# A change to a kernel

A Trainium2 kernel in raw Bass. Each change is traced through the code before it is run; then its result is given, and at the end why.

## The inputs

From the reference program:

~~~python
D_MODEL = 1024
BATCH = 1
SEQ = 256
DEPTH = 2
CHUNK = 64
Q_BLOCK = 128
N_MIXERS = 3
EPS = 1e-6
RET_HEADS = 4
RET_DK = D_MODEL
RET_DV = 2 * D_MODEL
RET_HK = RET_DK // RET_HEADS
RET_HV = RET_DV // RET_HEADS
RET_IN = 2 * RET_DK + 2 * RET_DV
ROPE_BASE = 10000.0
FOX_HEADS = 16
FOX_HD = 64
FOX_W = FOX_HEADS * FOX_HD
FOX_IN = 4 * FOX_W + FOX_HEADS
FOX_FORGET_BIAS = 2.0
GLA_HEADS = 4
GLA_DK = D_MODEL // 2
GLA_DV = D_MODEL
GLA_HK = GLA_DK // GLA_HEADS
GLA_HV = GLA_DV // GLA_HEADS
GLA_RANK = 16
GLA_TAU = 16.0
GLA_IN = 2 * GLA_DK + 2 * GLA_DV + GLA_RANK
MAX_POS_OFFSET = 100000
DEPTH_2 = 1
ATTN_WIDTH = D_MODEL // 2
ATTN_HEADS = 8
ATTN_HEAD_DIM = ATTN_WIDTH // ATTN_HEADS
DILATED_PAIRS = ((128, 1), (512, 4), (2048, 16))
ATTN_BLOCK = 128
ROPE_THETA = 10000.0
HGRN_WIDTH = D_MODEL - ATTN_WIDTH
HGRN_EXPAND = 128
HGRN_HEADS = HGRN_WIDTH // HGRN_EXPAND
HGRN_CHUNK = 16
MIX_WIDTH = ATTN_WIDTH + HGRN_WIDTH
NORM_EPS = 1e-6
_drawn_inputs = setup_inputs
def setup_inputs(seed=0):
    out = dict(first_inputs(seed))
    for name, value in second_inputs(seed + 1).items():
        if name != "x":
            out[name + "_2"] = value
    return out
def setup_inputs(seed=0):
    import zlib
    import numpy as np
    out = dict(_drawn_inputs(seed))
    spreads = {}
    factors = {'norm_g': 4.666,
     'fox_b_f': 3.889,
     'fox_q_gain': 8.0,
     'fox_k_gain': 8.0,
     'final_g': 4.754,
     'norm1_w_2': 4.29,
     'hgrn_norm_w_2': 6.869,
     'norm2_w_2': 4.286,
     'final_norm_w_2': 2.716}
    for name, (base, spread) in spreads.items():
        noise = np.random.default_rng([zlib.crc32(name.encode()), seed]).standard_normal(out[name].shape)
        drawn = base * np.exp(spread * noise) if base else spread * noise
        out[name] = __import__('jax').numpy.asarray(drawn.astype(out[name].dtype))
    for name, factor in factors.items():
        out[name] = (out[name] * factor).astype(out[name].dtype)
    return out
~~~

## The kernel

This version passes the check below. Parts that the changes do not touch are left out, as marked.

~~~python
from contextlib import ExitStack
import concourse.bass as bass
import numpy as np
from concourse import mybir
P = 128
D = 1024
S = 256
EPS = 1e-6
FF = 2816
NEG = -1.0e30
F32 = mybir.dt.float32
F32R = mybir.dt.float32r
BF16 = mybir.dt.bfloat16
I32 = mybir.dt.int32
U32 = mybir.dt.uint32
# ... lines 16 to 22 stand in the diff
    t = np.zeros((P, C_END), np.float32)
    i = np.arange(P)
    row, col = i[:, None], i[None, :]
    t[:, C_ID:C_ID + 128] = row == col
    t[:, C_TRI:C_TRI + 128] = row <= col
    half = np.arange(128, dtype=np.float32)
    t[:, C_INV:C_INV + 128] = np.power(np.float32(10000.0), -half / np.float32(128))[None, :]
    t[:, C_MD:C_MD + 128] = np.where(col <= row, 0.0, NEG)
    dist = 128 + row - col
    count = (dist <= 128).astype(np.float32) + (dist % 4 == 0) + (dist % 16 == 0)
    t[:, C_MO:C_MO + 128] = np.where(count > 0, 0.0, NEG)
    near = row - col
    own = np.where(near >= 0, 1.0 + (near % 4 == 0) + (near % 16 == 0), 0.0)
    t[:, C_CT:C_CT + 128] = own.T
    t[:, C_CT + 128:C_CT + 256] = count.T
    t[:, C_CT + 256:C_CT + 384] = own.T
    inv = np.power(np.float32(10000.0), -np.arange(32, dtype=np.float32) / np.float32(32))
    ang = (np.arange(S, dtype=np.float32)[:, None] * inv[None, :]).astype(np.float64)
    for m in range(2):
        t[:, C_CS + 32 * m:C_CS + 32 * m + 32] = np.cos(ang[128 * m:128 * m + 128])
        t[:, C_CS + 64 + 32 * m:C_CS + 96 + 32 * m] = np.sin(ang[128 * m:128 * m + 128])
    j, q = np.arange(P)[:, None], np.arange(S)[None, :]
    for h in range(4):
        lg = np.log1p(-np.exp2(-5.0 - h))
        dec = np.exp(lg * np.abs(q - j)) * (q // 64 >= j // 64) / 16.0
        t[:, C_DEC + 384 * h:C_DEC + 384 * h + 256] = dec
        t[:, C_DEC + 384 * h + 256:C_DEC + 384 * h + 384] = dec[:, 0:128]
# ... lines 50 to 61 left out
class Once:
    def __init__(self, eng):
        self.eng, self.passed = eng, {}
    def wait_ge(self, sem, n):
        if n > self.passed.get(id(sem), 0):
            self.passed[id(sem)] = n
            self.eng.wait_ge(sem, n)
NR, NH, UW = 8, 3, 1024
def rows_of(W, c0, w, k0, nk):
    return W[k0 * P:(k0 + nk) * P, c0:c0 + w].rearrange("(k p) n -> p k n", p=P)
def weight_stream(mod_w, W0, ret_w_out, W1, fox_w_out, W2, w_out2, WG, w_down):
    def chunk(W, c0):
        return [("w", [(rows_of(W, c0, 512, k, 2), 0)], 512) for k in range(0, 8, 2)]
    def outer(W, nk, columns=(0, 1)):
        ks = list(range(0, nk, 2))
        front = [("w", [(rows_of(W, 512 * c, 512, k, 2), 0)], 512) for k in ks[:-2] for c in columns]
        return front + [("w", [(rows_of(W, c, 512, k, 2), 0)], 512) for c in (0, 512) for k in ks[-2:]]
    def mod(layer, k, c0):
        return ("mod", [(rows_of(mod_w[layer], c0, D, k, 1), 0)], D, layer, k, c0)
# ... lines 81 to 85 left out
    for c0 in (4096 + 512, 2048 + 1024, 4096 + 1024, 2048 + 1536, 4096 + 1536):
        main += chunk(W0, c0)
    main += outer(ret_w_out, 16, (1, 0))
    mods = [mod(1, k, c0) for k in range(8) for c0 in (0, D)] + [mod(0, k, 2 * D) for k in range(8)]
    after = {}
    for j in range(24):
        after.setdefault(j * 15 // 8, []).append(mods[j])
    for n, u in enumerate(main):
        out += [u, *after.get(n, [])]
    fox = [u for c in range(8) for u in chunk(W1, 512 * c)]
    for n, u in enumerate(fox):
# ... lines 97 to 104 left out
    out += outer(w_out2, 8, (1, 0))
    for c in range(5):
        out += chunk(WG, 512 * c) + chunk(WG, FF + 512 * c)
# ... lines 108 to 118 stand in the diff
        out += [("logits", i)] * (i < n) + [("flip", i - 1)] * (1 <= i <= n) + [("values", i - 2)] * (i >= 2)
    return out
SPLIT_ORDER = [0, 2, 1, 3, 4, 5, 6, 7, 8, 9, 10, 11]
SUMMED = [(0,), (1,), (2, 3), (4, 5), (6, 7)]
def program(nc, x_in, c_in, pos_in, mod_w, mod_b, norm_g, ret_w_in, ret_w_out, fox_w_in, fox_b_f,
            fox_q_gain, fox_k_gain, fox_w_out, final_g, norm1_w, w_in2, lb_logits, hgrn_nw, w_out2,
            norm2_w, w_gate_up, w_down, final_nw, consts, out):
    with ExitStack() as ctx:
        def sb(name, shape, dt=F32):
            return ctx.enter_context(nc.sbuf_tensor(name, shape, dt))
        sig = Signals(lambda name: ctx.enter_context(nc.semaphore(name)))
# ... lines 130 to 137 left out
        head = sb("head", [P, C_DEC])
        idf = head[:, C_ID:C_ID + 128]
        tri = head[:, C_TRI:C_TRI + 128]
        invf = head[:, C_INV:C_INV + 128]
        ones = sb("ones", [P, P])
        idb = sb("idb", [P, P], BF16)
        mdb = sb("mdb", [P, 2, P], BF16)
# ... lines 145 to 150 left out
        st = sb("st", [P, 80])
# ... lines 152 to 162 left out
        T = [ctx.enter_context(nc.psum_tensor(f"T{i}", [P, 512], F32)) for i in range(4)]
        Z = G + T
# ... lines 165 to 192 left out
        qF = region(0, 4096).rearrange("p (h n) -> p h n", h=16)
        kF = region(4096, 4096).rearrange("p (h n) -> p h n", h=16)
        va = region(8192, 2080).rearrange("p (m h n) -> p m h n", m=2, h=16)
        aug = region(10272, 1056).rearrange("p (r h n) -> p r h n", r=2, h=8)
        sqt = region(11328, 512)
        PBf = region(11840, 1024).rearrange("p (r n) -> p r n", r=2)
        PTf = region(12864, 1024).rearrange("p (r n) -> p r n", r=2)
        zT = PTf[0:16, 0, 0:S]
# ... lines 201 to 213 left out
        mix = xn1
        qA = gate[:, 1, :].rearrange("p (b n) -> p b n", b=4)
        kA = region(11264, 1024).rearrange("p (b n) -> p b n", b=4)
        vaw = region(12288, 1040).rearrange("p (m h n) -> p m h n", m=2, h=8)
        PBw = fg.rearrange("p (r n) -> p r n", r=2)
        PTw = gate[:, 0, :].rearrange("p (r n) -> p r n", r=2)
        csb = head[:, C_CS:C_CS + 128].rearrange("p (f m n) -> p f m n", f=2, m=2)
        cT = head[:, C_CT:C_CT + 384]
# ... lines 222 to 226 left out
        item_of = [n for n, it in enumerate(items) if it[0] == "w"]
        unit_of = {n: u for u, n in enumerate(item_of)}
        NARROW = next(n for n, it in enumerate(items) if it[0] == "f")
        landed, total = {}, [0] * NR
        for n, it in enumerate(items):
            total[n % NR] += 16 * len(it[1])
            landed[n] = total[n % NR]
        def last_of(*fits):
            return max(n for n, it in enumerate(items) if it[0] == "mod" and it[3:4] + it[5:6] in fits)
        SS1 = last_of((1, 0), (1, D))
# ... lines 237 to 244 stand in the diff
            return raw[:, n % NR, 0:nk * w]
        block = ctx.enter_context(nc.Block())
        @block.tensor
        def _(e):
            on_ = Once(e)
            ring = [None] * 4
            held = set()
# ... lines 252 to 255 left out
            def bank(name, sem, n, hold=False):
                while at[0] % 4 in held:
                    at[0] += 1
                i = at[0] % 4
                at[0] += 1
                if ring[i] is not None:
                    on_.wait_ge(*ring[i])
                ring[i] = (sem, n)
                bank_of[name] = i
                if hold:
                    held.add(i)
                return T[i]
            def products(u, m, accs, a0, first, last):
                on_.wait_ge(sig["used"], item_of[u] + 1)
                if first and accs[2] is not None:
                    on_.wait_ge(*accs[2][m])
                j = u % NH
                for k in range(2):
# ... lines 274 to 278 left out
                    e.matmul(o, ah, wh, start=first and k == 0, stop=False)
                    e.matmul(o, ah, wl, start=False, stop=False)
                    done = e.matmul(o, al, wh, start=False, stop=last and k == 1)
# ... lines 282 to 287 left out
            def unit(u, accs, a0, first, last):
                for m in range(2):
                    products(u, m, accs, a0, first, last)
            def freed(b, m, name, n):
                g_free[2 * b + m] = (sig[name], n)
            def transposes(t, tiles, name):
                for n, s in enumerate(tiles):
                    d = e.transpose(t[:, n * P:(n + 1) * P], s, idf)
                d.then_inc(sig[name], 1)
            on_.wait_ge(sig["c_in"], 16)
            on_.wait_ge(sig["id_in"], 16)
            t = bank("c", sig["cact"], 1)
# ... lines 300 to 304 left out
            t = bank("rows", sig["rows_read"], 3)
            e.transpose(t[:, 0:P], rows[:, :], idf).then_inc(sig["rows_turned"], 1)
            turns = [0]
            def x_turn(src, k0, m):
                n = turns[0]
                turns[0] += 1
                t = bank(("x", n), sig["x_act"], 2 * SPLIT_ORDER.index(n) + 2)
# ... lines 312 to 407 left out
            def left(tiles, slot, sem, n):
                on_.wait_ge(sig[sem], n)
# ... lines 410 to 462 left out
            for i, (c, m) in enumerate(((0, 0), (1, 0), (0, 1), (1, 1))):
# ... lines 464 to 467 left out
            t = bank("warm", sig["warm"], 1)
# ... lines 469 to 473 left out
            def turn_heads(n):
                c, m = n // 2, n % 2
                on_.wait_ge(sig["aug"], (4, 6)[n] if n < 2 else 3 * n + 3)
                for hh in range(2):
                    t = bank(("heads", n, hh), sig["heads"], 2 * n + hh + 1)
# ... lines 479 to 481 left out
            def cumulate():
                on_.wait_ge(sig["log_f"], 2)
                on_.wait_ge(sig["small_in"], 64)
                t = bank("cum", sig["cum"], 1)
# ... lines 486 to 501 left out
            t = bank("forget", sig["forget"], 1)
# ... lines 503 to 512 left out
            t = bank("forget_t", sig["forget"], 2)
# ... lines 514 to 518 left out
            for c in range(1, 4):
                b = c % 2
                accs = pair(b)
                for k in range(4):
# ... lines 523 to 528 left out
                            turn_heads(0)
                            turn_heads(1)
                    elif k in (1, 2):
# ... lines 532 to 589 stand in the diff
            accs = pair(0)
            for k in range(4):
                unit(u, accs, 2 * k, k == 0, k == 3)
# ... lines 593 to 597 left out
            for m in range(2):
                freed(0, m, "va", m + 1)
            accs = pair(1)
            for k in range(4):
                unit(u, accs, 2 * k, k == 0, k == 3)
                u += 1
                for what, g in steps[3 * k:3 * k + 3]:
                    fox[what](g)
            for m in range(2):
                freed(1, m, "va", m + 3)
            accs = pair(0)
            for k in range(4):
                unit(u, accs, 2 * k, k == 0, k == 3)
                u += 1
                for what, g in steps[12 + 3 * k:15 + 3 * k]:
                    fox[what](g)
# ... lines 614 to 616 left out
            for k in range(4):
                unit(u, accs, 2 * k, k == 0, k == 3)
                u += 1
                for what, g in steps[(24, 27, 29, 31)[k]:(27, 29, 31, 34)[k]]:
                    fox[what](g)
# ... lines 622 to 624 left out
            for what, g in steps[34:]:
                fox[what](g)
# ... lines 627 to 642 left out
            for i, (c, m) in enumerate(((0, 0), (0, 1), (1, 0), (1, 1))):
# ... lines 644 to 646 left out
            def turn_four(name, n, src, sem, v):
                on_.wait_ge(sig[sem], v)
                t = bank((name, n), sig[name], n + 1)
                transposes(t, [src[:, i * P:(i + 1) * P] for i in range(4)], f"{name}_turned")
            def level(n):
# ... lines 652 to 655 left out
                if n == 8:
                    t = bank("level8", sig["far"], 1)
# ... lines 658 to 661 left out
                for m in range(2):
                    t = bank(("level", n, m), sig["near"], 2 * n + m + 1)
# ... lines 664 to 668 left out
            def turn_win(n):
                turn_four("wqk", n, PTw[:, n % 2, :], "win_rope", 4 * n + 4)
# ... lines 671 to 717 left out
                    turn_win(3)
                else:
                    level((5, None, 6, 7)[k])
# ... lines 721 to 729 stand in the diff
                left([mix[:, m, (k + i) * P:(k + i + 1) * P] for i in range(2) for m in range(2)], k, *done[0])
            accs = pair(1)
            for k in range(4):
# ... lines 733 to 736 left out
                for what, g in steps[(0, 2, 5, 8)[k]:(2, 5, 8, 11)[k]]:
                    win[what](g)
            for m in range(2):
                freed(1, m, "vb", m + 1)
            accs = pair(0)
            for k in range(4):
# ... lines 743 to 749 stand in the diff
                freed(0, m, "sgb", m + 1)
            on_.wait_ge(sig["vb"], 2)
            on_.wait_ge(sig["near"], 16)
            on_.wait_ge(sig["far"], 1)
            for m in range(2):
                t = bank(("hg_values", m), sig["hg_norm"], 4 + m)
# ... lines 756 to 763 left out
                d.then_inc(sig["hg_values"], 1)
            for n in range(4):
                k, c = n // 2, 1 - n % 2
# ... lines 767 to 773 stand in the diff
                for i in range(2):
                    unit(u, (2 * c, 2 * c + 1, None), 4 + 2 * i, False, i == 1)
                    u += 1
# ... lines 777 to 780 left out
            for i, (c, m) in enumerate(((0, 0), (0, 1), (1, 0), (1, 1))):
# ... lines 782 to 822 left out
        def _(e):
            on_ = Once(e)
            def bc(ap, *shape):
                return ap.to_broadcast(list(shape))
            def tt(o, a, b, op, name):
                e.tensor_tensor(o, a, b, op).then_inc(sig[name], 1)
# ... lines 829 to 839 left out
            def item():
# ... lines 841 to 853 left out
                _, _, _, layer, k, c0 = it
# ... lines 855 to 864 left out
            def root(o, ss, n, name, at_, act_name, act_n):
                ts(o, ss, 1.0 / n, EPS, ALU.mult, ALU.add, name)
                on_.wait_ge(sig[act_name], act_n)
                e.reciprocal(o, o).then_inc(sig[name], 1)
# ... lines 869 to 897 left out
            e.reciprocal(st[:, 0:2], st[:, 0:2]).then_inc(sig["rms"], 1)
# ... lines 899 to 998 left out
            def weighed(h):
# ... lines 1000 to 1010 left out
                for m in range(2):
# ... lines 1012 to 1014 left out
                    e.reciprocal(mv[:, 1:2], mv[:, 1:2]).then_inc(sig["weigh_dve"], 1)
# ... lines 1016 to 1089 left out
            def head_norm(n):
# ... lines 1091 to 1095 left out
                tt(aug[:, m, :, 0:64], G[2 * (c % 2) + m][:, :].rearrange("p (h n) -> p h n", h=8),
                   bc(s8[:, :, None], P, 8, 64), ALU.mult, "aug")
# ... lines 1098 to 1107 left out
            def head_rms(c):
                for m in range(2):
                    on_.wait_ge(sig["head_sq"], 2 * c + m + 1)
                    e.tensor_reduce(st[:, 24 + 8 * m:32 + 8 * m], PBf[:, m, :].rearrange("p (h n) -> p h n", h=8), AX.X, ALU.add).then_inc(sig["head_rms"], 1)
# ... lines 1112 to 1114 left out
            for c in range(4):
                for k in range(4):
# ... lines 1117 to 1120 left out
                    if c == 1 and k == 1:
                        on_.wait_ge(sig["cum_pe"], 1)
                        copy(fz[:, 3, :], T[bank_of["cum"]][:, 0:32], "cum")
# ... lines 1124 to 1126 left out
                if c == 0:
                    on_.wait_ge(sig["forget_pe"], 1)
                    copy(zT, T[bank_of["forget"]][0:16, 0:S], "forget")
# ... lines 1130 to 1136 left out
                else:
                    on_.wait_ge(sig["forget_pe"], 2)
                    on_.wait_ge(sig["small_in"], 64)
                    tt(fz[:, 0, :].rearrange("p (m n) -> p m n", m=2), T[bank_of["forget_t"]][:, 0:32].rearrange("p (m n) -> p m n", m=2),
                       bc(bf[:, None, :], P, 2, 16), ALU.add, "forget")
                    on_.wait_ge(sig["forget"], 2)
                    stt(fz[:, 1, :], fz[:, 0, :], -1.0, fz[:, 0, :], ALU.mult, ALU.max, "log_f")
                    on_.wait_ge(sig["log_act"], 2)
                    stt(fz[:, 2, :], fz[:, 0, :], 0.0, fz[:, 1, :], ALU.min, ALU.subtract, "log_f")
# ... lines 1146 to 1158 stand in the diff
                    if not windowed:
                        copy(o, t[:, :], f"{name}_turned")
                    elif m == 0:
                        tt(o.rearrange("p (h n) -> p h n", h=4), t[:, :].rearrange("p (h n) -> p h n", h=4),
                           bc(cT[:, None, 0:P], P, 4, P), ALU.mult, f"{name}_turned")
                    else:
# ... lines 1165 to 1176 stand in the diff
                    on_.wait_ge(sig[f"{name}_out"], 2 * o + 1)
                    tt(out_(h0, m), o4[:, :, 0:64], bc(rs[:, :, None], P, 4, 64), ALU.mult, f"{name}_out")
                return {"logits": logits, "flip": flip, "values": weighted}
            steps = attention_steps(len(FOX))
            fox = attention("fox", FOX, PTf, lambda h0, m: of[:, m, h0:h0 + 4, :])
            def gated_fox(c):
                for m in range(2):
                    on_.wait_ge(sig["fox_silu"], 2 * c + m + 1)
                    on_.wait_ge(sig["fox_out"], 8 * c + 2 * m + 6)
                    o = of[:, m, 8 * c:8 * c + 8, :].rearrange("p h n -> p (h n)")
                    tt(o, o, sgf[:, m, :] if c == 0 else sgf1[m], ALU.mult, "fox_gated")
# ... lines 1188 to 1190 left out
            for k in range(4):
                ring_to(u + 2)
                u += 1
                for what, g in steps[3 * k:3 * k + 3]:
                    fox[what](g)
            for k in range(4):
                ring_to(u + 2)
                u += 1
                for what, g in steps[12 + 3 * k:15 + 3 * k]:
                    fox[what](g)
            for k in range(4):
# ... lines 1202 to 1204 left out
                if k == 1:
                    fox[part[0][0]](part[0][1])
                    gated_fox(0)
                    part = part[1:]
                for what, g in part:
                    fox[what](g)
# ... lines 1211 to 1213 left out
            for what, g in steps[34:]:
                fox[what](g)
# ... lines 1216 to 1235 left out
            def norm_f():
# ... lines 1237 to 1240 left out
                tt(v, sx[:, :, 0], sx[:, :, 1], ALU.add, "norm_f")
                tt(w, sf[:, :, 0], sf[:, :, 1], ALU.add, "norm_f")
# ... lines 1243 to 1249 left out
                e.reciprocal(r1, r1).then_inc(sig["norm_f"], 1)
                on_.wait_ge(sig["norm_f_act"], 2)
                e.reciprocal(r2, r2).then_inc(sig["norm_f"], 1)
# ... lines 1253 to 1286 left out
            def next_level(n):
# ... lines 1288 to 1303 left out
                tt(q4[qn][:, :, 1, :], q4[qi][:, :, 1, :], bc(pr[:, :, 0:1], P, nb, m), ALU.mult, "hg_dve")
                tt(k4[kn][:, :, 0, :], k4[ki][:, :, 0, :], bc(pr[:, :, 1:2], P, nb, m), ALU.mult, "hg_dve")
                on_.wait_ge(sig["q_turned"], 2)
                tt(TM[n % 2][:, 0:nb][:, :, None], pr[:, :, 0:1], pr[:, :, 1:2], ALU.mult, "hg_dve")
            def rope_win(c, b):
                for m in range(2):
# ... lines 1310 to 1314 left out
                    stt(A, s, col(st, 76 + m), bc(csb[:, 0, m, None, :], P, 16, 32), ALU.mult, ALU.mult, "win_rope")
                    stt(B, s, col(st, 76 + m), bc(csb[:, 1, m, None, :], P, 16, 32), ALU.mult, ALU.mult, "win_rope")
                    A4 = sgf[:, 0, :].rearrange("p (h t n) -> p h t n", t=2, n=32)
                    B4 = sgf[:, 1, :].rearrange("p (h t n) -> p h t n", t=2, n=32)
                    o = PTw[:, n % 2, :].rearrange("p (h t n) -> p h t n", t=2, n=32)
                    on_.wait_ge(sig["win_rope"], 4 * n + 2)
                    on_.wait_ge(sig["wqk_turned"], n - 1)
                    tt(o[:, :, 0, :], A4[:, :, 0, :], B4[:, :, 1, :], ALU.subtract, "win_rope")
                    tt(o[:, :, 1, :], B4[:, :, 0, :], A4[:, :, 1, :], ALU.add, "win_rope")
# ... lines 1324 to 1359 left out
            for k in range(4):
                ring_to(u + 2)
                u += 1
                if k != 1:
# ... lines 1364 to 1370 stand in the diff
                for what, g in steps[(0, 2, 5, 8)[k]:(2, 5, 8, 11)[k]]:
                    win[what](g)
            for k in range(4):
                ring_to(u + 2)
                u += 1
                if k == 1:
                    left_low(0)
                for what, g in steps[(11, 14, 16, 18)[k]:(14, 16, 18, 18)[k]]:
                    win[what](g)
            s8 = st[:, 56:64]
            on_.wait_ge(sig["hg_sq"], 2)
# ... lines 1382 to 1385 left out
            for m in range(2):
                t = T[bank_of["hg_values", m]]
                tt(mix[:, m, 512:1024].rearrange("p (h n) -> p h n", h=4), t[:, :].rearrange("p (h n) -> p h n", h=4),
                   bc(s8[:, 4 * m:4 * m + 4, None], P, 4, P), ALU.mult, "hg_norm")
            def left_low_scaled(slot, k):
                i = lefts[0] = lefts[0] + 1
                t = T[bank_of["left", i]]
# ... lines 1393 to 1397 left out
            for n in range(4):
# ... lines 1399 to 1402 left out
                elif n == 1:
                    on_.wait_ge(sig["sgb"], 2)
                    for m in range(2):
                        on_.wait_ge(sig["hg_norm"], 4 + m)
                        tt(mix[:, m, 512:1024], mix[:, m, 512:1024], sgb[:, m, :], ALU.mult, "hg_norm")
                else:
                    left_low_scaled(2 * n, 2 * n - 4)
            def add_plain(c, m, b):
                cs_ = slice(512 * c, 512 * c + 512)
                on_.wait_ge(sig["g"], done_at[u_out[c], m])
                on_.wait_ge(sig["h"], 2)
                tt(x[:, m, cs_], G[2 * c + m][:, :], x[:, m, cs_], ALU.add, f"res{b}")
# ... lines 1415 to 1426 left out
            def hidden(c, w, ups, first):
                for m in range(2):
                    on_.wait_ge(sig["silu"], 2 * c + m + 1)
                    on_.wait_ge(sig["left_turned"], left_of_hid(c - 2))
                    stt(hid[:, c % 2, m, 0:w], ups[m][:, first:first + w], col(st, 72 + m), sgt[:, c % 2, m, 0:w],
# ... lines 1432 to 1435 left out
            for c in range(6):
                for k in range(4):
# ... lines 1438 to 1442 left out
                    if c == 0 and k == 2:
# ... lines 1444 to 1446 left out
                        tt(r, sx[:, :, 0], sx[:, :, 1], ALU.add, "rms2")
# ... lines 1448 to 1482 left out
        def _(e):
# ... lines 1484 to 1526 left out
            e.dma_start(head[:, 0:128], consts[:, 0:128]).then_inc(sig["id_in"], 16)
# ... lines 1528 to 1584 left out
            e.dma_start(dec, consts[:, C_DEC:C_DEC + 1536].rearrange("p (h n) -> p h n", h=4)).then_inc(sig["dec_in"], 16)
# ... lines 1586 to 1631 left out
            def gate_copies(layer):
                for n in range(2):
                    on_.wait_ge(sig["gate_rows"], 2 * layer + n + 1)
                    act(gate[:, layer, 512 * n:512 * n + 512], T[bank_of["gate", layer, n]][:, :], ACT.Copy, "gate")
            def square(c, m, b, n):
                cs_ = slice(512 * c, 512 * c + 512)
# ... lines 1638 to 1666 left out
            def heads(n):
                c, m = n // 2, n % 2
                on_.wait_ge(sig["rows_read"], 2)
                for hh in range(2):
                    h0 = 8 * (c % 2) + 4 * hh
                    on_.wait_ge(sig["heads_turned"], 2 * n + hh + 1)
                    act((qF, kF)[c // 2][0:66, h0:h0 + 4, m * P:(m + 1) * P],
                        T[bank_of["heads", n, hh]][0:66, :].rearrange("p (h n) -> p h n", h=4), ACT.Copy, "heads",
                        scale=gains[:, c // 2:c // 2 + 1])
            u += 2
            for c in range(4):
                for k in range(4):
# ... lines 1679 to 1682 left out
                    if c == 1 and k == 3:
                        heads(0)
                        heads(1)
                    elif c > 1 and k in (1, 2):
                        heads(2 * c - 3 + k)
                on_.wait_ge(sig["g"], done_at[u - 1, 1])
                for m in range(2):
                    on_.wait_ge(sig["head_rms"], 4 * c + m - 3)
                    act(PBf[:, m, :], G[2 * (c % 2) + m][:, :], ACT.Square, "head_sq")
# ... lines 1692 to 1696 left out
                    on_.wait_ge(sig["log_act"], 1)
                    act(fz[:, 1, :], fz[:, 1, :], ACT.Ln, "log_act", bias=ones[:, 0:1])
            def weights_of(name, groups, PB, steps):
# ... lines 1700 to 1706 stand in the diff
                    on_.wait_ge(sig[f"{name}_flip"], g - 1)
                    for k in range(n):
                        act(PB[:, r, k * nk:(k + 1) * nk], t[:, k * nk:(k + 1) * nk], ACT.Exp,
                            f"{name}_exp" if k == n - 1 else None, bias=col(st, 44 + 4 * r + k))
            steps = attention_steps(len(FOX))
            for k in range(4):
                ring_to(u + 2)
                u += 1
                if k in (1, 2):
                    heads(5 + k)
                elif k == 3:
                    gate_copies(1)
            def fox_va(c, b):
                on_.wait_ge(sig["g"], done_at[u - 1, 1])
                on_.wait_ge(sig["v_one"], 1)
                for m in range(2):
                    act(va[:, m, 8 * c:8 * c + 8, 0:64], G[2 * b + m][:, :].rearrange("p (h n) -> p h n", h=8), ACT.Copy, "va")
# ... lines 1724 to 1730 left out
            for k in range(4):
                ring_to(u + 2)
                u += 1
                weights_of("fox", FOX, PBf, steps[3 * k:3 * k + 3])
            fox_va(1, 1)
            for k in range(4):
                ring_to(u + 2)
                u += 1
                weights_of("fox", FOX, PBf, steps[12 + 3 * k:15 + 3 * k])
            fox_silu(0, 0)
            for k in range(4):
                ring_to(u + 2)
                u += 1
                weights_of("fox", FOX, PBf, steps[(24, 27, 29, 31)[k]:(27, 29, 31, 34)[k]])
# ... lines 1745 to 1748 left out
            weights_of("fox", FOX, PBf, steps[34:])
# ... lines 1750 to 1773 left out
            def from_four(name, n, o, f, scale=1.0):
                on_.wait_ge(sig[f"{name}_turned"], n + 1)
                act(o, T[bank_of[name, n]][:, :].rearrange("p (h n) -> p h n", h=4), f, name, scale=scale)
            def turned_win(n):
                m = n % 2
                from_four("wqk", n, (qA, kA)[n // 2][:, :, m * P:(m + 1) * P], ACT.Copy, (0.125, 1.0)[n // 2])
# ... lines 1780 to 1784 left out
            for k in range(4):
# ... lines 1786 to 1789 left out
                cs_ = slice(512 * c, 512 * c + 512)
# ... lines 1791 to 1831 left out
            for m in range(2):
                act(vaw[:, m, :, 0:64], G[m][:, :].rearrange("p (h n) -> p h n", h=8), ACT.Copy, "vaw", scale=col(st, 76 + m))
            steps = attention_steps(len(WIN))
            for k in range(4):
                ring_to(u + 2)
                u += 1
                if k == 0:
                    on_.wait_ge(sig["level"], 17)
                    act(SH[:, 1, :, :], T[bank_of["level8"]][:, :].rearrange("p (h n) -> p h n", h=4), ACT.Copy, "far")
                weights_of("win", WIN, PBw, steps[(0, 2, 5, 8)[k]:(2, 5, 8, 11)[k]])
            on_.wait_ge(sig["g"], done_at[u - 1, 1])
            for m in range(2):
                act(vb[:, m, :], G[2 + m][:, :], ACT.Copy, "vb", scale=col(st, 76 + m))
            for k in range(4):
                ring_to(u + 2)
                u += 1
                if k == 1:
                    left_high(0)
                weights_of("win", WIN, PBw, steps[(11, 14, 16, 18)[k]:(14, 16, 18, 18)[k]])
            on_.wait_ge(sig["g"], done_at[u - 1, 1])
            on_.wait_ge(sig["hg_dve"], 27)
            for m in range(2):
                act(sgb[:, m, :], G[m][:, :], ACT.Silu, "sgb", scale=col(st, 76 + m))
            for m in range(2):
                on_.wait_ge(sig["hg_values"], m + 1)
                act(TM[0][:, 512 * m:512 * m + 512], T[bank_of["hg_values", m]][:, :], ACT.Square, "hg_sq")
            on_.wait_ge(sig["hg_norm"], 2)
            act(st[:, 56:64], st[:, 56:64], ACT.Sqrt, "hg_norm_act")
            def left_high_scaled(slot, k):
                i = lefts[0] = lefts[0] + 1
                t = T[bank_of["left", i]]
# ... lines 1863 to 1878 left out
            on_.wait_ge(sig["win_flip"], len(WIN))
# ... lines 1880 to 1926 left out
        def _(e):
# ... lines 1928 to 1947 left out
            e.tensor_copy(idb[:, :], idf).then_inc(sig["masks"], 1)
            e.dma_start(head[:, C_INV:C_INV + P], consts[:, C_INV:C_INV + P]).then_inc(sig["small_in"], 16)
            e.dma_start(head[:, C_TRI:C_TRI + P], consts[:, C_TRI:C_TRI + P]).then_inc(sig["small_in"], 16)
            on_.wait_ge(sig["used"], 2)
            fill(acc[:, :], 0.0, "acc_zero")
            on_.wait_ge(sig["acc_zero"], 1)
# ... lines 1954 to 1962 stand in the diff
            e.dma_start(gate[0:1, 1, :], mod_b[1:2, 2 * D:3 * D]).then_inc(sig["acc_in"], 16)
            on_.wait_ge(sig["weigh"], 8)
            on_.wait_ge(sig["left_turned"], 8)
            on_.wait_ge(sig["res0"], 8)
            fill(va[:, :, :, 64:65], 1.0, "v_one")
            on_.wait_ge(sig["fox_logits"], len(FOX))
            e.dma_start(fg, final_g.rearrange("(a n) -> a n", a=1).partition_broadcast(P).rearrange("p a n -> p (a n)")).then_inc(sig["mix_in"], 16)
            e.dma_start(lvl, consts[:, C_LVL:C_LVL + 1024]).then_inc(sig["mix_in"], 16)
            on_.wait_ge(sig["mix_in"], 32)
            for i, (c, m) in enumerate(((0, 0), (0, 1), (1, 0), (1, 1))):
                cs_ = slice(512 * c, 512 * c + 512)
                on_.wait_ge(sig["res1"], 2 * i + 2)
                e.tensor_tensor(f2[:, m, cs_], x[:, m, cs_], fg[:, cs_], ALU.mult).then_inc(sig["f_prod"], 1)
            on_.wait_ge(sig["fox_flip"], len(FOX))
            on_.wait_ge(sig["fox_values"], len(FOX))
            fill(vaw[:, :, :, 64:65], 1.0, "v_one")
        @block.sync
        def _(e):
# ... lines 1981 to 1991 left out
            for n, (_, srcs, w, *_) in enumerate(items):
# ... lines 1993 to 2024 left out
~~~

## The check

Each version is built for the chip and then run in the instruction-level simulator with its race detector on. The run must end, and the outputs must be finite and agree with the reference within bounds. A version can fail by a data race, a semaphore race, a deadlock, NaN or inf, wrong values, a read of memory that it has not written, or a refusal by the build. The simulator fills memory that was never written with NaN and refuses most reads of bytes that still belong to an earlier tile.

## Change 1, to the kernel above

~~~diff
--- before.py
+++ after.py
@@ -16,7 +16,7 @@
 ALU = mybir.AluOpType
 ACT = mybir.ActivationFunctionType
 AX = mybir.AxisListType
-C_ID, C_TRI, C_INV, C_MD, C_MO, C_CT, C_CS, C_DEC = 0, 128, 256, 384, 512, 640, 1024, 1152
+C_ID, C_TRI, C_INV, C_MO, C_MD, C_CT, C_CS, C_DEC = 0, 128, 256, 384, 512, 640, 1024, 1152
 C_LVL = C_DEC + 1536
 C_END = C_LVL + 8 * 128
 def constants():
@@ -108,11 +108,13 @@
     for k in range(0, 8, 2):
         out.append(("w", [(rows_of(WG, 2560, 256, k, 2), 0), (rows_of(WG, FF + 2560, 256, k, 2), 256)], 512))
     return out + outer(w_down, 22, (1, 0))
-def attention_groups(h0s):
+def fox_groups():
     out = []
-    for h0 in h0s:
+    for h0 in (0, 4, 8, 12):
         out += [(h0, 0, (h0, h0 + 1, h0 + 2, h0 + 3)), (h0, 1, (h0, h0 + 2)), (h0, 1, (h0 + 1, h0 + 3))]
     return out
+def win_groups():
+    return [(0, (0, 2, 4, 6)), (0, (1, 3, 5, 7)), (1, (0, 2)), (1, (1, 3)), (1, (4, 6)), (1, (5, 7))]
 def attention_steps(n):
     out = []
     for i in range(n + 2):
@@ -237,8 +239,8 @@
         GATE0, GATE1 = last_of((0, 2 * D)), last_of((1, 2 * D))
         done_at = {}
         bank_of = {}
-        FOX = attention_groups((0, 4, 8, 12))
-        WIN = attention_groups((0, 4))
+        FOX = fox_groups()
+        WIN = win_groups()
         def raw_tile(n):
             w = items[n][2]
             nk = 1024 // w if items[n][0] != "f" else 8
@@ -532,58 +534,77 @@
                         turn_heads(2 * c - 3 + k)
                 for m in range(2):
                     freed(b, m, "aug", 3 * (2 * c + m) + 1)
-            def attention(name, groups, lhs, rhs, values, parts, off_mask, vdone, qkdone):
-                keep = {}
-                turned_back = [0]
-                def logits(g):
-                    h0, m, hs = groups[g]
-                    nk, n = P * (m + 1), len(hs)
-                    for sem, v in qkdone(h0):
-                        on_.wait_ge(sig[sem], v)
-                    t = bank((name, "logits", g), sig[f"{name}_exp"], g + 1)
-                    order = sorted(range(n), key=lambda a: (hs[a] % 2 if parts else 0, a))
-                    on_.wait_ge(sig["masks"], 2)
-                    for i, a in enumerate(order):
-                        o = t[:, a * nk:(a + 1) * nk]
-                        if parts and i > 0 and hs[a] % 2 != hs[order[i - 1]] % 2:
-                            on_.wait_ge(sig[f"{name}_swap"], turned_back[0])
-                        e.matmul(o, lhs(hs[a], m), rhs(hs[a], nk), start=True, stop=False)
-                        if m == 1 and off_mask:
-                            e.matmul(o[:, 0:P], idb[:, :], mdb[:, 1, :], start=False, stop=False)
-                        d = e.matmul(o[:, nk - P:nk], idb[:, :], mdb[:, 0, :], start=False, stop=True)
-                        if parts and i + 1 < n and hs[order[i + 1]] % 2 != hs[a] % 2:
-                            d.then_inc(sig[f"{name}_swap"], 1)
-                            turned_back[0] += 1
-                    d.then_inc(sig[f"{name}_logits"], 1)
-                def flip(g):
-                    on_.wait_ge(sig[f"{name}_exp"], g + 1)
-                    PB = PBw if parts else PBf
-                    t = bank((name, "flip", g), sig[f"{name}_turned"], g + 1)
-                    transposes(t, [PB[:, g % 2, a * P:(a + 1) * P] for a in range(4)], f"{name}_flip")
-                def weighted(g):
-                    h0, m, hs = groups[g]
-                    first, last = g == 0 or groups[g - 1][:2] != (h0, m), g + 1 == len(groups) or groups[g + 1][:2] != (h0, m)
-                    o = 2 * (h0 // 4) + m
-                    on_.wait_ge(sig[f"{name}_turned"], g + 1)
-                    for sem, v in vdone(h0):
-                        on_.wait_ge(sig[sem], v)
-                    if first:
-                        keep["o"] = bank((name, "values", o), sig[f"{name}_out"], 2 * o + 2, hold=True)
-                    t = keep["o"]
-                    PT = PTw if parts else PTf
-                    for a, h in enumerate(hs):
-                        c0 = 65 * (h - h0)
-                        for j in range(m + 1):
-                            d = e.matmul(t[:, c0:c0 + 65], PT[:, g % 2, (a * (m + 1) + j) * P:(a * (m + 1) + j + 1) * P],
-                                         values[:, j, h, :], start=j == 0, stop=j == m)
-                    d.then_inc(sig[f"{name}_values"], 1)
-                    if last:
-                        held.discard(bank_of[name, "values", o])
-                return {"logits": logits, "flip": flip, "values": weighted}
+            def diagonal(t):
+                e.matmul(t[:, :].rearrange("p (h n) -> p h n", h=4), idb[:, :], mdb[:, 1:2, :].to_broadcast([P, 4, P]), start=True, stop=False)
+            def flip(name, g, PB):
+                on_.wait_ge(sig[f"{name}_exp"], g + 1)
+                t = bank((name, "flip", g), sig[f"{name}_turned"], g + 1)
+                transposes(t, [PB[:, g % 2, a * P:(a + 1) * P] for a in range(4)], f"{name}_flip")
+            def fox_logits(g):
+                h0, m, hs = FOX[g]
+                nk = P * (m + 1)
+                on_.wait_ge(sig["heads"], 8 + 4 * (h0 // 8) + 2 + h0 // 4 % 2 + 1)
+                on_.wait_ge(sig["masks"], 2)
+                t = bank(("fox", "logits", g), sig["fox_exp"], g + 1)
+                if m == 0:
+                    diagonal(t)
+                for a, h in enumerate(hs):
+                    o = t[:, a * nk:(a + 1) * nk]
+                    d = e.matmul(o, qF[0:66, h, m * P:(m + 1) * P], kF[0:66, h, 0:nk], start=m > 0, stop=m == 0 and a == 3)
+                    if m:
+                        d = e.matmul(o[:, P:nk], idb[:, :], mdb[:, 1, :], start=False, stop=True)
+                d.then_inc(sig["fox_logits"], 1)
+            fox_held = {}
+            def fox_values(g):
+                h0, m, hs = FOX[g]
+                first, last = g == 0 or FOX[g - 1][:2] != (h0, m), g + 1 == len(FOX) or FOX[g + 1][:2] != (h0, m)
+                o = 2 * (h0 // 4) + m
+                on_.wait_ge(sig["fox_turned"], g + 1)
+                on_.wait_ge(sig["va"], 2 * (h0 // 8) + 2)
+                if first:
+                    fox_held["o"] = bank(("fox", "values", o), sig["fox_out"], 2 * o + 2, hold=True)
+                t = fox_held["o"]
+                for a, h in enumerate(hs):
+                    c0 = 65 * (h - h0)
+                    for j in range(m + 1):
+                        d = e.matmul(t[:, c0:c0 + 65], PTf[:, g % 2, (a * (m + 1) + j) * P:(a * (m + 1) + j + 1) * P],
+                                     va[:, j, h, :], start=j == 0, stop=j == m)
+                d.then_inc(sig["fox_values"], 1)
+                if last:
+                    held.discard(bank_of["fox", "values", o])
+            def win_logits(g):
+                if g % 2:
+                    return
+                m, heads = WIN[g][0], (WIN[g][1], WIN[g + 1][1])
+                nk = P * (m + 1)
+                on_.wait_ge(sig["wqk"], 4)
+                on_.wait_ge(sig["masks"], 2)
+                t = [bank(("win", "logits", g + z), sig["win_exp"], g + z + 1) for z in range(2)]
+                for z in range(2):
+                    if m == 0:
+                        diagonal(t[z])
+                    else:
+                        e.matmul(t[z][:, :].rearrange("p (h a n) -> p h a n", h=2, a=2), idb[:, :],
+                                 mdb[:, None, :, :].to_broadcast([P, 2, 2, P]), start=True, stop=False)
+                for a in range(len(heads[0])):
+                    for z in range(2):
+                        h, half = heads[z][a], slice(64 * z, 64 * z + 64)
+                        d = e.matmul(t[z][:, a * nk:(a + 1) * nk], qA[half, h // 2, m * P:(m + 1) * P], kA[half, h // 2, 0:nk], start=False,
+                                     stop=a + 1 == len(heads[0]))
+                        if a + 1 == len(heads[0]):
+                            d.then_inc(sig["win_logits"], 1)
+            def win_values(g):
+                m, heads = WIN[g]
+                on_.wait_ge(sig["win_turned"], g + 1)
+                on_.wait_ge(sig["vaw"], 2)
+                t = bank(("win", "values", g), sig["win_out"], 2 * g + 2)
+                for a, h in enumerate(heads):
+                    for j in range(m + 1):
+                        d = e.matmul(t[:, 65 * a:65 * a + 65], PTw[:, g % 2, (a * (m + 1) + j) * P:(a * (m + 1) + j + 1) * P],
+                                     vaw[:, j, h, :], start=j == 0, stop=j == m)
+                d.then_inc(sig["win_values"], 1)
             steps = attention_steps(len(FOX))
-            fox = attention("fox", FOX, lambda h, m: qF[0:66, h, m * P:(m + 1) * P], lambda h, n: kF[0:66, h, 0:n], va,
-                            False, False, lambda h0: [("va", 2 * (h0 // 8) + 2)],
-                            lambda h0: [("heads", 8 + 4 * (h0 // 8) + 2 + h0 // 4 % 2 + 1)])
+            fox = {"logits": fox_logits, "flip": lambda g: flip("fox", g, PBf), "values": fox_values}
             def left_of(k, c):
                 left([of[:, m, 2 * (k + i):2 * (k + i) + 2, :].rearrange("p h n -> p (h n)") for i in range(2) for m in range(2)],
                      8 + k, "fox_gated", 2 * c + 2)
@@ -721,9 +742,7 @@
             for m in range(2):
                 freed(0, m, "vaw", m + 1)
             steps = attention_steps(len(WIN))
-            win = attention("win", WIN, lambda h, m: qA[64 * (h % 2):64 * (h % 2) + 64, h // 2, m * P:(m + 1) * P],
-                            lambda h, n: kA[64 * (h % 2):64 * (h % 2) + 64, h // 2, 0:n], vaw,
-                            True, True, lambda h0: [("vaw", 2)], lambda h0: [("wqk", 4)])
+            win = {"logits": win_logits, "flip": lambda g: flip("win", g, PBw), "values": win_values}
             def left_mix(k, *done):
                 for sem, v in done:
                     on_.wait_ge(sig[sem], v)
@@ -743,7 +762,7 @@
                 unit(u, accs, 16 + 2 * k, k == 0, k == 3)
                 u += 1
                 if k == 1:
-                    left_mix(0, ("win_out", 4))
+                    left_mix(0, ("win_out", 8))
                 for what, g in steps[(11, 14, 16, 18)[k]:(14, 16, 18, 18)[k]]:
                     win[what](g)
             for m in range(2):
@@ -767,7 +786,7 @@
                 unit(u, pair(c) if k == 0 else (2 * c, 2 * c + 1, None), 2 * k, k == 0, False)
                 u += 1
                 if n == 0:
-                    left_mix(2, ("win_out", 8))
+                    left_mix(2, ("win_out", 12))
                 elif n >= 2:
                     left_mix(2 * n, ("hg_norm", 7))
             for c in range(2):
@@ -1146,13 +1165,13 @@
             def attention(name, groups, PT, out_):
                 windowed = name == "win"
                 def logits(g):
-                    n, r = len(groups[g][2]), g % 2
+                    n, r = len(groups[g][-1]), g % 2
                     t = T[bank_of[name, "logits", g]]
                     on_.wait_ge(sig[f"{name}_logits"], g + 1)
                     on_.wait_ge(sig[f"{name}_exp"], g - 1)
                     e.tensor_reduce(st[:, 44 + 4 * r:44 + 4 * r + n], t[:, :].rearrange("p (h n) -> p h n", h=n), AX.X, ALU.max, negate=True).then_inc(sig[f"{name}_max"], 1)
                 def flip(g):
-                    m = groups[g][1]
+                    m = groups[g][-2]
                     t, o = T[bank_of[name, "flip", g]], PT[:, g % 2, :]
                     on_.wait_ge(sig[f"{name}_flip"], g + 1)
                     on_.wait_ge(sig[f"{name}_values"], g - 1)
@@ -1165,12 +1184,22 @@
                         tt(o.rearrange("p (h n) -> p h n", h=2), t[:, :].rearrange("p (h n) -> p h n", h=2),
                            bc(cT[:, None, P:3 * P], P, 2, 2 * P), ALU.mult, f"{name}_turned")
                 def weighted(g):
+                    rs = st[:, 52:56]
+                    if windowed:
+                        m, heads = groups[g]
+                        n = len(heads)
+                        o4 = T[bank_of[name, "values", g]][:, 0:65 * n].rearrange("p (h n) -> p h n", h=n)
+                        on_.wait_ge(sig["win_values"], g + 1)
+                        on_.wait_ge(sig["win_out"], 2 * g)
+                        e.reciprocal(rs[:, 0:n, None], o4[:, :, 64:65]).then_inc(sig["win_out"], 1)
+                        on_.wait_ge(sig["win_out"], 2 * g + 1)
+                        tt(out_(m, heads), o4[:, :, 0:64], bc(rs[:, 0:n, None], P, n, 64), ALU.mult, "win_out")
+                        return
                     h0, m, _ = groups[g]
                     if g + 1 < len(groups) and groups[g + 1][:2] == (h0, m):
                         return
                     o = 2 * (h0 // 4) + m
                     o4 = T[bank_of[name, "values", o]][:, 0:260].rearrange("p (h n) -> p h n", h=4)
-                    rs = st[:, 52:56]
                     on_.wait_ge(sig[f"{name}_values"], g + 1)
                     on_.wait_ge(sig[f"{name}_out"], 2 * o)
                     e.reciprocal(rs[:, :, None], o4[:, :, 64:65]).then_inc(sig[f"{name}_out"], 1)
@@ -1364,7 +1393,8 @@
                     level((5, None, 6, 7)[k])
                     next_level((5, None, 6, 7)[k])
             steps = attention_steps(len(WIN))
-            win = attention("win", WIN, PTw, lambda h0, m: mix[:, m, 64 * h0:64 * h0 + 256].rearrange("p (h n) -> p h n", h=4))
+            mix_heads = mix[:, :, 0:512].rearrange("p m (h t n) -> p m h t n", t=2, n=64)
+            win = attention("win", WIN, PTw, lambda m, heads: mix_heads[:, m, heads[0] // 2:heads[-1] // 2 + 1, heads[0] % 2, :])
             for k in range(4):
                 ring_to(u + 2)
                 u += 1
@@ -1700,7 +1730,7 @@
                 for what, g in steps:
                     if what != "logits":
                         continue
-                    n, r = len(groups[g][2]), g % 2
+                    n, r = len(groups[g][-1]), g % 2
                     nk = 512 // n
                     t = T[bank_of[name, "logits", g]]
                     on_.wait_ge(sig[f"{name}_max"], g + 1)
@@ -1954,9 +1984,9 @@
             e.dma_start(acc[0:1, 0:2 * D], mod_b[1:2, 0:2 * D]).then_inc(sig["acc_in"], 16)
             e.dma_start(acc[0:1, 2 * D:3 * D], mod_b[0:1, 2 * D:3 * D]).then_inc(sig["acc_in"], 16)
             on_.wait_ge(sig["used"], 12)
-            e.dma_start(head[:, C_MD:C_DEC], consts[:, C_MD:C_DEC]).then_inc(sig["head2_in"], 16)
+            e.dma_start(head[:, C_MO:C_DEC], consts[:, C_MO:C_DEC]).then_inc(sig["head2_in"], 16)
             on_.wait_ge(sig["head2_in"], 16)
-            e.tensor_copy(mdb[:, :, :], head[:, C_MD:C_MD + 256].rearrange("p (a n) -> p a n", a=2)).then_inc(sig["masks"], 1)
+            e.tensor_copy(mdb[:, :, :], head[:, C_MO:C_MO + 256].rearrange("p (a n) -> p a n", a=2)).then_inc(sig["masks"], 1)
             on_.wait_ge(sig["rope"], 32)
             fill(gate[:, 1, :], 0.0, "acc_zero")
             on_.wait_ge(sig["acc_zero"], 2)
~~~

### Trace

1. Hunks in order.
- Constants: `C_MO` = 384 and `C_MD` = 512 swap places.
- Groups: `fox_groups` keeps the old triples; `win_groups` gives six `(m, heads)` pairs.
- `FOX`, `WIN` are built from these.
- TensorE: `attention` is split into `diagonal`, `flip`, `fox_logits`, `fox_values`, `win_logits`, `win_values`. The `win_swap` waits go. `win_logits` takes two T banks on even g; win values use one bank per group, not held.
- `win` dict rebound.
- `left_mix(0)` waits `win_out` 8, `left_mix(2)` waits 12.
- VectorE: `groups[g][-1]`, `[-2]`; a windowed `weighted` per group; `mix_heads` view.
- ScalarE: `groups[g][-1]`.
- GpSimd: DMA and `mdb` copy start at `C_MO`.

2. Masks. `head[:, C_MO:C_DEC]` covers 384..1152 as before. `mdb[:, 0]` is now the off-block mask and `mdb[:, 1]` the diagonal mask. `diagonal` and the fox m=1 matmul read `mdb[:, 1]`, and the win m=1 seed reads (off, diagonal) per head, matching key blocks 0 and 1. Both wait `masks` 2. No printed line still reads `mdb[:, 0]` as diagonal.

3. Fox logits accumulation. The Trainium skill, "PSUM — Partial Sum Buffer", states that a first matmul clears the bits of the whole bank on the quadrants it writes, and later ones add where bits are set. For m=0, `diagonal` writes all 512 columns with `start=True`, then four `start=False` matmuls add. For m=1, head a=0 starts on columns 0..255 and its mask adds on 128..255 before head a=1 starts on 256..511; head 0's data stay. Sums are right. The broadcast moving operand has a step-0 middle dimension and 512 columns; the Trainium skill does not say whether step 0 is refused there.

4. Row tiles. `qA[half]` alternates partitions 0..63 (z=0) and 64..127 (z=1), each into its own `t[z]`. Even heads sit in `heads[0]`, odd in `heads[1]`, so `half` equals `64*(h%2)`. Within one `win_logits` call, different row tiles never share a bank when `t[0]` and `t[1]` differ, which consecutive `bank` calls give. This replaces `win_swap`. The 128-row seed precedes them in the same bank, in matmul program order.

5. Steps for n=6, reading `attention_steps` as i = 0..7: 0 L0, 1 L1, 2 F0, 3 L2, 4 F1, 5 V0, 6 L3, 7 F2, 8 V1, 9 L4, 10 F3, 11 V2, 12 L5, 13 F4, 14 V3, 15 F5, 16 V4, 17 V5. That is 18, matching the slices ending at 18.

6. Bank ring on TensorE, start slot s=0, nothing held (fox discards its holds). `left_mix(0)` falls between steps 13 and 14; `left` is left out, and VectorE reads `bank_of["left", i]`, so it takes one bank.
- L0: slots 0 (`win_exp` 1), 1 (`win_exp` 2).
- F0: slot 2 (`win_turned` 1).
- L2: slot 3 (`win_exp` 3), slot 0 after `win_exp` 1 (now `win_exp` 4).
- F1: slot 1 after `win_exp` 2.
- V0: slot 2 after `win_turned` 1 (now `win_out` 2).
- F2: waits `win_exp` 3, slot 3.
- V1: slot 0, whose entry is `win_exp` 4.

7. Can `win_exp` reach 4 when V1 waits? It needs ScalarE Exp of g=3, which waits `win_max` 4 and `win_flip` g-1 = 2. F1 gives `win_flip` 2 earlier. VectorE `logits(3)` is step 6, waits `win_logits` 4 (given in L2) and `win_exp` 2; before it VectorE runs V0, needing `win_values` 1, issued already. ScalarE has steps 5..7 in k=2, behind `ring_to`, whose body is left out; TensorE reaches V1 in k=3 after its unit, the same k alignment as before. This wait is met.

8. Continuing the ring.
- V1 leaves slot 0 with `win_out` 4.
- L4 (step 9): slot 1 after `win_turned` 2 (now `win_exp` 5), slot 2 after `win_out` 2 (now `win_exp` 6). Both come from VectorE steps 4 and 5.
- F3: waits `win_exp` 4, slot 3 after `win_turned` 3 (step 7); now `win_turned` 4.
- V2 (step 11): slot 0 after `win_out` 4 (step 8); now `win_out` 6.
- F4 (13): waits `win_exp` 5, slot 1; now `win_turned` 5.
- `left_mix(0)`: waits `win_out` 8, then slot 2 after `win_exp` 6.

9. Is `win_out` 8 reachable there? Each VectorE `weighted(g)` adds 2, so 8 needs `weighted(3)`, which waits `on_.wait_ge(sig["win_values"], g + 1)` = 4. In the second loop TensorE runs:
`if k == 1: left_mix(0, ("win_out", 8))`
`for what, g in steps[(11, 14, 16, 18)[k]:(14, 16, 18, 18)[k]]`.
At k=0 it issues steps 11..13 (V2, L5, F4). At k=1 `left_mix` comes first, and V3 is step 14, the first of the slice 14:16, after the wait. At that point `win_values` is 3 (V0, V1, V2).

10. Check of the index against the passing code. There `win_out` 4 needed outputs o=0 and o=1, ending with groups g=0 and g=2, so V2 at step 11, issued in k=0. That agrees with the numbering of step 5 and shows the wait was placed after the last step it needed. With the new groups, `win_out` stands at 6 at most after V2. `win_values` is incremented only in TensorE's `win_values`, and `win_out` only in VectorE's `weighted`.

11. The cycle. `left_mix` does `for sem, v in done: on_.wait_ge(sig[sem], v)` on TensorE. TensorE stops on `win_out` >= 8 before issuing V3. VectorE at k=1 runs `left_low(0)` ahead of steps 14:16, and that reads the `left` bank TensorE has not yet filled; even past it, `weighted(3)` waits `win_values` 4. The matmul that would increment it lies behind TensorE's wait in the same instruction stream. The value 8 is the right data requirement, since columns 0..255 at m=1 include heads 1 and 3 from g=3, but its position precedes its producer. This holds on every schedule.

12. Remaining places. `left_mix(2, ("win_out", 12))` follows all 18 steps; 6 groups × 2 = 12 is reachable. `mix_heads[:, m, 0:4, t]` for g=0,1 and `[0:2]`, `[2:4]` for m=1 give n heads of 64 columns, matching `o4`. `rs` reuse is closed by `win_out` 2g and 2g+1. PT reuse is closed by `win_values` g-1. `win_values` uses `start=j == 0` per head, each group finished before the next start; at most 260 columns. Counts `win_flip` and `win_logits` still reach 6.

13. Earlier hazards. A `win_logits` increment per z fires on that bank's last matmul, and VectorE then reads slot t[0] while TensorE writes t[1], a different bank. Bank reuse waits follow the ring in steps 6 and 8. No race before step 13 of the schedule shows in the printed lines.

14. Forecast. The certain fault is the cycle of steps 9 to 11: TensorE waits `win_out` 8 before issuing the g=3 values matmul that VectorE needs to produce it. A refusal of the broadcast moving operand would come earlier but is only possible. The run is expected to hang.

Verdict before the run: it deadlocks (chance of passing: 3 in 100).

### Result

The version deadlocked.

~~~text
DeadlockException: Deadlock detected!
simulate(): machine quiescent with 7 timeline(s) still parked — deadlock:
  Core 0: ACT waits for PE, PE waits for DVE, DVE waits for ACT.
  Core 0: ACT is stuck at I-6367 (Activation, kernel.py:1519): left_turned (Sem131) is 12 and must be >= 13. PE I-2667 (Matmult, kernel.py:297) would add 1, but comes 4 instructions after I-2663, where PE is stuck; 14 more instructions would add to it.
  Core 0: PE is stuck at I-2663 (EventSemaphore, just before kernel.py:297): win_out (Sem181) is 6 and must be >= 8. DVE I-5138 (Reciprocal, kernel.py:1194) would add 1, but comes 2 instructions after I-5135, where DVE is stuck; 5 more instructions would add to it.
  Core 0: DVE is stuck at I-5135 (TensorTensor, kernel.py:847): left_hi (Sem212) is 12 and must be >= 13. ACT I-6367 (Activation, kernel.py:1519) would add 1, but ACT is stuck at it; 14 more instructions would add to it.
  Core 0: SP is stuck at I-7119 (DMACopy, kernel.py:2029): used (Sem115) is 165 and must be >= 166. DVE I-5145 (TensorTensor, kernel.py:847) would add 1, but comes 6 instructions after I-5135, where DVE is stuck; 73 more instructions would add to it.
  Core 0: PL is stuck at I-7273 (EventSemaphore, just after kernel.py:1960): barrier_Pool_Activation_PE_DVE_SP_gather (Sem96) is 0 and must be >= 4. ACT I-7264 (Drain, just after kernel.py:1955) would add 1, but comes 223 instructions after I-6367, where ACT is stuck; 3 more instructions would add to it.
~~~

## Trying a fix

Steps 9 to 11 found this cycle. PE waits for `win_out` 8 with 6 reached, DVE is parked in `left_low(0)` on `left_hi` 13, and ACT waits for `left_turned` 13. All three calls must follow group 3's values, in the `k == 1` slice, so each moves to `k == 2`.

~~~diff
--- before.py
+++ after.py
@@ -762,5 +762,5 @@
                 unit(u, accs, 16 + 2 * k, k == 0, k == 3)
                 u += 1
-                if k == 1:
+                if k == 2:
                     left_mix(0, ("win_out", 8))
                 for what, g in steps[(11, 14, 16, 18)[k]:(14, 16, 18, 18)[k]]:
@@ -1404,5 +1404,5 @@
                 ring_to(u + 2)
                 u += 1
-                if k == 1:
+                if k == 2:
                     left_low(0)
                 for what, g in steps[(11, 14, 16, 18)[k]:(14, 16, 18, 18)[k]]:
@@ -1876,5 +1876,5 @@
                 ring_to(u + 2)
                 u += 1
-                if k == 1:
+                if k == 2:
                     left_high(0)
                 weights_of("win", WIN, PBw, steps[(11, 14, 16, 18)[k]:(14, 16, 18, 18)[k]])
~~~

V3 now issues at k=1, and VectorE's `weighted(3)` raises `win_out` to 8 before `left_low(0)`. With the start slot called 0, V3 takes slot 2, F5 slot 3, the left bank slot 0 after `win_out` 6, V4 slot 1 and V5 slot 2; every entry has an earlier producer. The order of left indices is unchanged. The risks are a left-out wait inside `left_high` or `ring_to`, and wrong values or a race in the six-group code that the hang hid. Chance of passing: 85 in 100.

The patched version passed the check.

The pass confirms the placement: the patch cures the fault and keeps the value 8; it was not run on a chip. It gives up placing these calls before steps 14 and 15. "All three calls must follow" is too strong: ScalarE's `weights_of` skips all but logits, and steps 14 to 17 hold none. No run tested its hunk alone. Placing DVE in `left_low(0)` and giving `left` one bank rested on left-out lines.

## Why change 1 failed

The rule comes from the code: a `wait_ge` holds back everything issued after it on that engine, so a count must not depend on the waiting engine's own later instruction.

The kernel before the change had the same `k == 1` placement, but its wait was for 4, reached after group 2 at step 11.

A chip would hang too: the Trainium skill, "Debugging Trainium Hangs", names unsatisfiable semaphore waits as a cause.

The trace in hindsight. Step 9 decided it, and step 10's count of 6 matches the message.

Step 11 saw that VectorE's `left_low(0)` comes ahead of its steps, but left ScalarE out of the reported cycle. Its reading of `left_low` rested on a left-out body, as step 6 did for `left` and step 7 for `ring_to`.

The doubt of steps 3 and 14 is settled for the check: the step-0 moving operand was built, and the patched version keeps it. The pass showed no second fault.

To carry over. When regrouping work raises a wait value, find what produces the new count and check that every instruction of the waiting engine on which it depends, directly or through other engines, is issued before the wait. Check the matching call sites on the other engines the same way.
